# A change to a kernel

A Trainium2 kernel in raw Bass. Each change is traced through the code before it is run; then its result is given, and at the end why.

## The inputs

From the reference program:

~~~python
D_MODEL = 1024
BATCH = 1
SEQ = 512
DEPTH = 1
DEC_BATCH = 8
DEC_SEQ = 1
PAST_LEN = 2048
PAGE_SIZE = 128
HEAD_DIM = 64
D_MIX = D_MODEL
GROUP_W = D_MIX // 4
C_CONV = GROUP_W
H_NSA = GROUP_W // HEAD_DIM
H_MOBA = GROUP_W // HEAD_DIM
C_POOL = GROUP_W
CONV_W = 31
L_CMP = 32
CMP_STRIDE = 16
L_SEL = 64
N_SEL = 16
WINDOW = 512
MOBA_BLOCK = 256
MOBA_TOPK = 3
POOL_WINDOWS = (2, 4, 8, 16)
POOL_GROUPS = len(POOL_WINDOWS)
POOL_GW = C_POOL // POOL_GROUPS
POOL_MAX = max(POOL_WINDOWS)
D_FF = 4 * D_MODEL
ALPHA = (2 * DEPTH) ** 0.25
BETA = (8 * DEPTH) ** -0.25
LN_EPS = 1e-5
Q_CHUNK = 64
WIN_QBLOCK = 128
ATTN_SCALE = HEAD_DIM ** -0.5
N_CONV_IN = 2 * C_CONV
N_NSA_Q = H_NSA * HEAD_DIM
N_NSA_KV = 6 * HEAD_DIM
N_NSA_G = 3 * H_NSA
N_MOBA_IN = 3 * H_MOBA * HEAD_DIM
N_POOL_IN = C_POOL
N_IN = N_CONV_IN + N_NSA_Q + N_NSA_KV + N_NSA_G + N_MOBA_IN + N_POOL_IN
IN_SPLITS = tuple(int(s) for s in np.cumsum([N_CONV_IN, N_NSA_Q, N_NSA_KV, N_NSA_G, N_MOBA_IN]))
~~~

The reference program's inputs, by name, type and shape:

~~~text
x_prompt: float32 [1, 512, 1024]
x_sample: float32 [8, 1, 1024]
cache_moba_kv: float32 [1, 160, 128, 2, 4, 64]
cache_nsa_kv: float32 [1, 160, 128, 4, 64]
state_nsa_win: float32 [1, 8, 512, 2, 64]
state_conv: float32 [1, 8, 30, 256]
state_pool: float32 [1, 8, 15, 256]
page_table: int32 [8, 16]
w_in: float32 [1, 1024, 2188]
conv_dw: float32 [1, 31, 256]
conv_dw_b: float32 [1, 256]
conv_ln_g: float32 [1, 256]
conv_ln_b: float32 [1, 256]
conv_pw: float32 [1, 256, 256]
nsa_cmp_pos: float32 [1, 2, 32, 64]
nsa_cmp_w1: float32 [1, 2, 2048, 64]
nsa_cmp_w2: float32 [1, 2, 64, 64]
pool_w: float32 [1, 4, 64, 64]
pool_scale: float32 [1, 256]
w_out: float32 [1, 1024, 1024]
ln1_g: float32 [1, 1024]
ln1_b: float32 [1, 1024]
w_up: float32 [1, 1024, 4096]
w_down: float32 [1, 4096, 1024]
ln2_g: float32 [1, 1024]
ln2_b: float32 [1, 1024]
~~~

## The kernel

This version passes the check below. Parts that the changes do not touch are left out, as marked.

~~~python
import concourse.bass as bass
from concourse import mybir
from contextlib import ExitStack
import numpy as np
F32 = mybir.dt.float32
F32R = mybir.dt.float32r
I32 = mybir.dt.int32
ALU = mybir.AluOpType
ACT = mybir.ActivationFunctionType
AX = mybir.AxisListType
P = 128
D = 1024
KT = D // P
T, B = 512, 8
NT = T + B
HALF = NT // 2
H, HD = 4, 64
PAGE, PAGES = 128, 16
NPOOL = 160
NCHUNK = 128
NCMP = NCHUNK - 1
NCMP_P = T // 16 - 1
NSELB = 33
CW = 31
ALPHA = 2.0 ** 0.25
EPS = 1e-5
NEG = -1e30
FF = 4 * D
NG = 4
QT = T // P
S_CMP, S_Q, S_KSEL, S_KWIN, S_V, S_GATE, S_CA, S_CG, S_PO, S_MQ, S_MK, S_MV = 0, 1, 3, 4, 5, 6, 7, 9, 11, 13, 15, 17
NSLOT = 19
PANEL_SLOT = [S_CMP, S_CA, S_CA + 1, S_CG, S_CG + 1, S_Q, S_Q + 1, S_PO, S_PO + 1, S_MQ, S_MQ + 1,
              S_GATE, S_KSEL, S_V, S_MK, S_MK + 1, S_MV, S_MV + 1]
NSA_PANEL = PANEL_SLOT.index(S_Q + 1)
N_IN_PANELS = len(PANEL_SLOT)
GATE_PANEL = PANEL_SLOT.index(S_GATE)
NGATE = 12
ROW_SLOTS = [(S_GATE, S_KSEL, S_V, S_KWIN), (S_Q, S_Q + 1, S_MQ, S_MQ + 1), (S_MK, S_MK + 1, S_MV, S_MV + 1)]
MIX_SLOT = [S_CA, S_CA + 1, S_Q, S_Q + 1, S_MQ, S_MQ + 1, S_PO, S_PO + 1]
MIX_ORDER = [0, 1, 6, 7, 2, 3, 4, 5]
OUT0 = N_IN_PANELS
FFN = []
# ... lines 44 to 46 left out
N_PANELS = FF0 + len(FFN)
NRAW, NW = 3, 2
NCONSTS = 7
C_ID, C_CAUS, C_CMPM, C_COVER, C_DELTA, C_HM, C_INVC, C_INVW = 0, 128, 256, 380, 413, 421, 425, 457
NCONST = 459
V_DW, V_DWB, V_CG, V_CB, V_PS, V_G1, V_B1, V_G2, V_B2, V_POS, V_W2, V_PW, V_PO = (
    0, 62, 64, 66, 68, 70, 78, 86, 94, 102, 134, 198, 710)
NVEC = 966
UNITS = [(_k, _h, _i) for _i in range(QT) for _h in range(H) for _k in ("cmp", "sel", "win")]
UNITS += [("moba", _h, _i) for _i in range(QT) for _h in range(H)]
NU = len(UNITS)
NNSA = 3 * H * QT
GROUP = [u // 3 if u < NNSA else NNSA // 3 + u - NNSA for u in range(NU)]
NGROUP = GROUP[-1] + 1
FIRST = [u == 0 or GROUP[u] != GROUP[u - 1] for u in range(NU)]
LAST = [u == NU - 1 or GROUP[u] != GROUP[u + 1] for u in range(NU)]
MU = B * 4
LAG = 3
ATT_PANEL = 15
PAD = ("pad", 0)
PADS = (0, 0, 0, 0, 0)
PER_PANEL = 7
TAPS = [(k, t) for k in range(CW) for t in range(2)]
def timeline():
# ... lines 71 to 73 left out
    def panel(i, mid=()):
        out = []
        if i + 1 < N_PANELS and i + 1 != OUT0:
            out.append(("split", i + 1))
        if i + NRAW < N_PANELS and (i >= OUT0 or i + NRAW < OUT0):
            out.append(("load_panel", i + NRAW))
        out.append(("mm", i))
        out += list(mid)
        out.append(("evac", i))
        return out
    def spread(first, n, extras):
        out = []
        for q in range(n):
            out.append(("att", first + q))
            out += [s for s in extras[q * len(extras) // n:(q + 1) * len(extras) // n] if s != PAD]
        return out
    def pieces(i, first, n, extras):
        out = [s for s in panel(i) if s[0] not in ("mm", "evac")]
        q = 0
        for s in spread(first, n, extras):
            if s[0] == "att":
                out.append(("mm", i, q, n))
                q += 1
            out.append(s)
        return out + [("evac", i)]
# ... lines 99 to 101 left out
    att = 0
    M = lambda lo, hi: [s for u in range(lo, hi) for s in (("mu", u), ("mp", u - 1))]
# ... lines 104 to 163 left out
TL = timeline()
ACC = []
# ... lines 166 to 174 left out
PAIR = [1 if NACC0 <= n < NACC1 else n % 2 for n in range(len(ACC))]
ACC_NO = {k: n for n, k in enumerate(ACC)}
def reader(key):
    kind, n = key
    if kind == "mm":
        if OUT0 <= n < FF0 or (n >= FF0 and FFN[n - FF0][0] == "down"):
            return 1
        return 0
    return {"pool": 0, "cmean": 1, "cvar": 0, "cpw": 0}[kind]
def nread(key):
    r = reader(key)
    return sum(reader(k) == r for k in ACC[:ACC_NO[key] + 1])
USES = [[], [], [], []]
for _s in [s for s in TL if s[0] in ("zrow", "vrow", "csc", "ctr", "cimp", "win", "mu", "mp", "stat", "back", "spv", "mpv", "fin")]:
    _k, _n = _s
    _banks = {"csc": (0,), "ctr": (1,), "cimp": (0, 1), "win": (0, 1), "back": (0, 1), "fin": (0, 1)}.get(_k, ())
# ... lines 191 to 204 left out
def nth(bank, step):
    return USES[bank].index(step)
def build(nc, a, o):
    ctx = ExitStack()
    with ctx:
        def sem(name):
            return ctx.enter_context(nc.semaphore(name))
        at = [16512]
        def place(name, shape, dt=F32, offset=None):
            size = 4
            for s in shape[1:]:
                size *= s
            if offset is None:
                offset = at[0]
                at[0] += (size + 31) // 32 * 32
            return nc.alloc_sbuf_tensor_at(name, shape, dt, offset=offset)
# ... lines 221 to 230 left out
        zT = place("zT", [P, NSLOT, NT])
        o_a = at[0]
        w1 = place("w1", [P, 16, P])
        at[0] = o_a + 16384
# ... lines 235 to 239 left out
        PB = place("PB", [P, 2, T], F32, o_a + 16384)
        PT = place("PT", [P, 2, T], F32, o_a + 16384 + 4096)
# ... lines 242 to 244 left out
        WB = place("WB", [B, 13, P], F32, o_op + 2 * NT * 4)
# ... lines 246 to 260 left out
        OM = place("OM", [P, MU, HD], F32, o_a)
        kcT = place("kcT", [HD, B, P])
        Pwin = place("Pwin", [P, B, P], F32, at[0] - 4096)
        Vn = place("Vn", [P, 3, QT, P])
        zs = place("zs", [B, 12, P])
        cst = place("cst", [P, NCONST])
        vec = place("vec", [P, NVEC])
        QNa = place("QNa", [P, B, 32])
        QNb = place("QNb", [P, B, 32])
        QM = place("QM", [P, 2, B, 32])
        vc = place("vc", [P, B, HD])
        kcp = place("kcp", [P, 32])
        vcp = place("vcp", [P, HD])
# ... lines 274 to 279 left out
        gT = place("gT", [P, QT, NGATE])
# ... lines 281 to 286 left out
        ps_small = place("ps_small", [P, 32])
# ... lines 288 to 311 left out
        ident = cst[:, C_ID:C_ID + P]
# ... lines 313 to 317 left out
        psum = ctx.enter_context(nc.psum_tensor("psum", [P, 8, 512], F32))
        def acc(key):
            p = PAIR[ACC_NO[key]]
            return psum[:, 2 * p:2 * p + 2, :]
        def read(eng, key):
            eng.wait_ge(acc_read[reader(key)], nread(key))
        def bank_read(eng, k, step):
            eng.wait_ge(bfree[k], nth(k, step) + 1)
        raw_in = [sem(f"raw_in{i}") for i in range(NRAW)]
        xk_in = [sem(f"x_in{k}") for k in range(KT)]
# ... lines 328 to 342 left out
        ssel_mm, ssel_sub, ssel_exp = sem("ssel_mm"), sem("ssel_sub"), sem("ssel_exp")
        glu_done, conv_done = sem("glu_done"), sem("conv_done")
        zr_mm, zr_done, zc_mm, vn_done, gate_t, gate_done = sem("zr_mm"), sem("zr_done"), sem("zc_mm"), sem("vn_done"), sem("gate_t"), sem("gate_done")
        qk_done, max_done, exp_done, scaled, tr_done, pt_done, pv_done, o_done, r_done = (
            sem("qk_done"), sem("max_done"), sem("exp_done"), sem("scaled"), sem("tr_done"), sem("pt_done"),
            sem("pv_done"), sem("o_done"), sem("r_done"))
        pool_d, pool_mm, pool_done = sem("pool_d"), sem("pool_mm"), sem("pool_done")
        cm_mm, cd_done, csq_done, cv_mm, cstd, cn_done, cth, cact, cpw_mm, cpw_done = (
            sem("cm_mm"), sem("cd_done"), sem("csq_done"), sem("cv_mm"), sem("cstd"), sem("cn_done"), sem("cth"),
# ... lines 352 to 373 left out
            def load_panel(i):
                if i >= NRAW:
                    sp_.wait_ge(l_done, i - NRAW + 1)
                if OUT0 <= i < OUT0 + NRAW:
                    sp_.wait_ge(spv_mm, i - OUT0 + 1)
                dst = raw[:, i % NRAW, :]
                if i == GATE_PANEL:
                    sp_.dma_start(dst[:, 0:KT * NGATE], a["w_gate"]).then_inc(raw_in[i % NRAW], 16)
                else:
                    sp_.dma_start(dst, a["panels"][i - (i > GATE_PANEL)]).then_inc(raw_in[i % NRAW], 16)
            def pages(first, n):
                return nc.values_load_multi_w_load_instructions(
                    page_ids[0:1, first:first + n], [mybir.EngineType.SP])[1]
            def load_unit(q):
                for p, v in enumerate(pages(q * 4, 4)):
                    sp_.dma_start(moba_ring[q % 4][:, p, :],
                                  a["moba_pages"][bass.ds(v, 1)].rearrange("a p n -> (a p) n")).then_inc(moba_in[q % 4], 16)
# ... lines 391 to 480 left out
        def _(pe):
            mm = nc.tensor.matmul
            def acc_wait(key):
                n = ACC_NO[key]
                last = [m for m in range(n) if PAIR[m] == PAIR[n]]
                if last:
                    read(pe, ACC[last[-1]])
                if n >= NACC1 and n < NACC1 + 2:
                    for k in range(4):
                        pe.wait_ge(bfree[k], len(USES[k]))
            def panel(i, q=0, parts=1):
# ... lines 492 to 496 left out
                M = P
                if i < N_IN_PANELS:
                    xh, xl = opH, opL
                    if i == GATE_PANEL:
                        M = NGATE
# ... lines 502 to 530 left out
            def compress(rhs, n):
                for kv in range(2):
                    for r in range(8):
                        last = mm(psum[:, 4, kv * 256:kv * 256 + n], w1[:, kv * 8 + r, :], rhs(kv, r),
                                  start=(r == 0), stop=(r == 7))
                last.then_inc(cmp_mm, 1)
            def cmp_kv(idx, n):
                pe.wait_ge(hid_done, idx + 1)
                if idx:
                    pe.wait_ge(kc_done, idx)
                mm(psum[0:HD, 5, 0:n], vec[0:HD, V_W2:V_W2 + HD], hu[0:HD, 0, 0:n], start=True, stop=True)
                mm(psum[0:n, 5, 256:256 + HD], hu[HD:P, 0, 0:n], vec[HD:P, V_W2:V_W2 + HD], start=True, stop=True).then_inc(kv_mm, 1)
            def sel_scores(b):
                if b >= 2:
                    pe.wait_ge(ssel_sub, b - 1)
                for j in range(4):
                    half, pg = j // 2, j % 2
                    last = mm(psum[32 * j:32 * j + 32, 6 + b % 2, :], (QNa, QNb)[half][:, b, :],
                              nsa_ring[:, b % 2, pg * 8:pg * 8 + 8, P:192], start=True, stop=True, skip_group_check=True)
                last.then_inc(ssel_mm, 1)
            def qk(u):
                kind, h, i = UNITS[u]
                if u >= 2:
                    pe.wait_ge(exp_done, u - 1)
                elif u == 0:
                    pe.wait_ge(gate_t, 1)
                else:
                    pe.wait_ge(vn_done, 1)
                base = HD * (h % 2)
                n = NCMP_P if kind == "cmp" else P * (i + 1)
                if kind == "moba":
                    q, k = zT[base:base + HD, S_MQ + h // 2, i * P:(i + 1) * P], zT[base:base + HD, S_MK + h // 2, 0:n]
                else:
                    q = zT[base:base + HD, S_Q + h // 2, i * P:(i + 1) * P]
                    k = kcp[base:base + HD, 0:n] if kind == "cmp" else zT[base:base + HD, S_KSEL if kind == "sel" else S_KWIN, 0:n]
                mm(psum[:, 4 + u % 2, 0:n], q, k, start=True, stop=True).then_inc(qk_done, 1)
            def tr(u):
                kind, h, i = UNITS[u]
                pe.wait_ge(scaled, u + 1)
                if u:
                    pe.wait_ge(pt_done, u)
                if kind == "cmp":
                    nc.tensor.transpose(psum[0:NCMP_P, 6, 0:P], PB[:, u % 2, 0:NCMP_P], ident).then_inc(tr_done, 1)
                    return
                for j in range(i + 1):
                    last = nc.tensor.transpose(psum[:, 6, j * P:(j + 1) * P], PB[:, u % 2, j * P:(j + 1) * P], ident)
                last.then_inc(tr_done, 1)
            def pv(u):
                kind, h, i = UNITS[u]
                pe.wait_ge(pt_done, u + 1)
                if kind == "moba":
                    bank_read(pe, h // 2, ("vrow", h // 2))
                g = GROUP[u]
                if FIRST[u] and g >= 2:
                    pe.wait_ge(o_done, g - 1)
                base = HD * (h % 2)
                out = psum[base:base + HD, 7, 0:P]
                if kind == "cmp":
                    last = mm(out, vcp[0:NCMP_P, :], PT[0:NCMP_P, u % 2, 0:P], start=True, stop=False, skip_group_check=True)
                else:
                    src, off = {"sel": (0, 0), "win": (0, HD), "moba": (1 + h // 2, base)}[kind]
                    for j in range(i + 1):
                        last = mm(out, Vn[:, src, j, off:off + HD], PT[:, u % 2, j * P:(j + 1) * P],
                                  start=(FIRST[u] and j == 0), stop=(LAST[u] and j == i), skip_group_check=True)
                last.then_inc(pv_done, 1)
            def bank(k, step):
                n = nth(k, step)
                if n:
                    pe.wait_ge(bfree[k], n)
                else:
                    read(pe, ACC[max(m for m in range(NACC1) if PAIR[m] == k // 2)])
            for step in TL:
# ... lines 603 to 642 left out
                elif kind == "att":
                    if n < NU:
                        qk(n)
                    if 2 <= n < NU + 2:
                        tr(n - 2)
                    if n >= 3:
                        pv(n - 3)
                elif kind == "pool":
                    acc_wait(step)
                    pe.wait_ge(pool_d, n + 1)
                    for hf in range(2):
# ... lines 654 to 749 left out
                elif kind == "spv":
# ... lines 751 to 766 left out
                    V = selV[b]
# ... lines 768 to 800 left out
                elif kind == "mean":
                    k = part[0]
                    m = ("mm", (OUT0 if n == 0 else N_PANELS - KT) + k)
                    read(pe, m)
                    if n == 0 and k == 0:
                        pe.wait_ge(exp_done, NU)
                        pe.wait_ge(pt_done, NU)
                        pe.wait_ge(o_done, NGROUP)
                    for hf in range(2):
                        last = mm(psum[:, 4 + hf, 0:HALF], mean1024[:, :], xres[:, k, hf * HALF:(hf + 1) * HALF],
                                  start=(k == 0), stop=(k == KT - 1))
                    if k == KT - 1:
# ... lines 813 to 821 left out
        def _(act):
            fn = nc.scalar.activation
            steps = [0]
            def chain(ins):
                steps[0] += 1
                ins.then_inc(ach, 1)
                act.wait_ge(ach, steps[0])
            def zview(ap):
                return ap.rearrange("p (a b) -> p a b", a=2)
            up_no = 0
            for step in TL:
# ... lines 833 to 901 left out
                elif kind == "vrow":
                    act.wait_ge(zc_mm, n + 3)
                    fn(Vn[:, n + 1, :, :], psum[:, n % 2, :].rearrange("p (a b) -> p a b", a=QT), ACT.Copy).then_inc(bfree[n % 2], 1)
                elif kind == "selv" and n % 2 == 1:
                    if n == 1:
# ... lines 907 to 912 left out
                elif kind == "att":
                    if n < NU:
                        u = n
                        ukind, h, i = UNITS[u]
                        m = NCMP_P if ukind == "cmp" else P * (i + 1)
                        act.wait_ge(max_done, u + 1)
                        if u >= 2:
                            act.wait_ge(tr_done, u - 1)
                            act.wait_ge(r_done, u - 1)
                        fn(PB[:, u % 2, 0:m], psum[:, 4 + u % 2, 0:m], ACT.Exp, bias=ps_small[:, u % 2:u % 2 + 1],
                           accum_out=ps_small[:, 4 + u % 2:5 + u % 2]).then_inc(exp_done, 1)
                    if 2 <= n < NU + 2:
                        u = n - 2
                        ukind, h, i = UNITS[u]
                        act.wait_ge(tr_done, u + 1)
                        if u >= 2:
                            act.wait_ge(pv_done, u - 1)
                        if ukind == "cmp":
                            fn(PT[0:NCMP_P, u % 2, 0:P], psum[0:NCMP_P, 6, 0:P], ACT.Copy).then_inc(pt_done, 1)
                        else:
                            fn(PT[:, u % 2, 0:P * (i + 1)], psum[:, 6, 0:P * (i + 1)], ACT.Copy).then_inc(pt_done, 1)
                    if n >= 3 and LAST[n - 3]:
                        u = n - 3
                        ukind, h, i = UNITS[u]
                        base = HD * (h % 2)
                        slot = (S_MQ if ukind == "moba" else S_Q) + h // 2
                        act.wait_ge(pv_done, u + 1)
                        fn(zT[base:base + HD, slot, i * P:(i + 1) * P], psum[base:base + HD, 7, 0:P], ACT.Copy).then_inc(o_done, 1)
                elif kind == "pool":
                    act.wait_ge(pool_mm, n + 1)
                    act.wait_ge(out_early, 32)
# ... lines 944 to 955 left out
                elif kind == "cpw":
                    for m in range(2):
                        act.wait_ge(cpw_mm, m + 1)
                        fn(zview(zT[:, S_CA + m, :]), acc(("cpw", m))[:, :, 0:HALF], ACT.Copy, scale=0.5).then_inc(acc_read[0], 1)
                elif kind == "csc":
# ... lines 961 to 999 left out
                elif kind == "msplit":
                    if n == 0:
                        act.wait_ge(mm_done, N_IN_PANELS)
                        read(act, ACC[NACC1 - 1])
                    if n == 4:
                        act.wait_ge(o_done, NGROUP)
                        bank_read(act, 0, ("fin", 0))
                        bank_read(act, 1, ("fin", 0))
                    k = MIX_ORDER[n]
                    fn(opH[:, k, :], zT[:, MIX_SLOT[k], :], ACT.Copy).then_inc(mixh, 1)
                elif kind == "evac" and n >= FF0 and FFN[n - FF0][0] == "up":
# ... lines 1011 to 1017 left out
                    if m == 0 and g >= 2:
                        act.wait_ge(mm_done, FF0 + FFN.index(("down", g - 2, KT - 1)) + 1)
                    fn(hidH[g % 2][:, m, :], relu[:, up_no % 2, :], ACT.Square).then_inc(hidh_done, 1)
                    up_no += 1
# ... lines 1022 to 1037 left out
        def _(pool):
            steps = [0]
            def chain(ins):
                steps[0] += 1
                ins.then_inc(pch, 1)
                pool.wait_ge(pch, steps[0])
# ... lines 1044 to 1047 left out
            for kind, n, *part in TL:
                if kind == "pdiff":
# ... lines 1050 to 1057 left out
                    else:
                        pool.wait_ge(pool_mm, 1)
                    def double(dst, src, w):
                        copy(dst[:, 0:w], src[:, 0:w])
                        chain(tt(dst[:, w:T], src[:, w:T], src[:, 0:T - w], ALU.add))
# ... lines 1063 to 1076 left out
                            chain(tt(pb[rows, T:NT], pb[rows, T:NT], sp[rows, n, :, 15 - k], ALU.add))
                    chain(nc.gpsimd.tensor_scalar(pb[:, T:NT], pb[:, T:NT], cst[:, C_INVW + n:C_INVW + n + 1], None, ALU.mult))
                    tt(pb[:, :], pb[:, :], x, ALU.subtract).then_inc(pool_d, 1)
                if kind == "att" and 1 <= n <= NU:
                    u = n - 1
                    ukind, h, i = UNITS[u]
                    m = NCMP_P if ukind == "cmp" else P * (i + 1)
                    pool.wait_ge(r_done, u + 1)
                    nc.gpsimd.tensor_scalar(PB[:, u % 2, 0:m], PB[:, u % 2, 0:m], ps_small[:, 8 + u % 2:9 + u % 2], None, ALU.mult).then_inc(scaled, 1)
                elif kind == "ln" and n == 0:
                    for k in range(KT):
                        pool.wait_ge(vln, k + 1)
                        nc.gpsimd.tensor_scalar(xres[:, k, :], lnt[:, k % 4, :], vec[:, V_B1 + k:V_B1 + k + 1], None, ALU.add).then_inc(ln_n, 1)
                elif kind == "evac" and n >= FF0 and FFN[n - FF0][0] == "up":
                    read(pool, ("mm", n))
                    if up_no >= 2:
                        pool.wait_ge(hid_l_done, up_no - 1)
                    nc.gpsimd.tensor_tensor(hsq[:, up_no % 2, :], relu[:, up_no % 2, :], relu[:, up_no % 2, :], ALU.mult).then_inc(sq_done, 1)
                    up_no += 1
        @block.vector
        def _(dve):
            tt, ts, stt, red = nc.vector.tensor_tensor, nc.vector.tensor_scalar, nc.vector.scalar_tensor_tensor, nc.vector.tensor_reduce
            steps = [0]
            def chain(ins):
                steps[0] += 1
                ins.then_inc(vch, 1)
                dve.wait_ge(vch, steps[0])
            def zview(ap):
                return ap.rearrange("p (a b) -> p a b", a=2)
            def spread(ap, m):
                return ap.unsqueeze(len(ap.shape)).to_broadcast(list(ap.shape) + [m])
            def spread_at(ap, axis, m):
                shape = list(ap.shape)
                return ap.unsqueeze(axis).to_broadcast(shape[:axis] + [m] + shape[axis:])
            up_no = 0
            taps = 0
            for step in TL:
# ... lines 1114 to 1174 left out
                elif kind == "taps":
                    for k, t in TAPS[n[0]:n[1]]:
                        w = vec[:, V_DW + t * CW + k:V_DW + t * CW + k + 1]
                        if k == 0:
                            ts(yc[:, t, 0:T], zc[:, t, 0:T], w, vec[:, V_DWB + t:V_DWB + t + 1], ALU.mult, ALU.add).then_inc(vtap, 1)
                        else:
                            dve.wait_ge(vtap, taps - 1)
# ... lines 1182 to 1190 left out
                elif kind == "zcols":
                    dve.wait_ge(gate_t, 1)
                    ts(gT[:, :, :], gT[:, :, :], 0.5, 0.5, ALU.mult, ALU.add).then_inc(gate_done, 1)
                elif kind == "att":
                    if n < NU:
                        u = n
                        ukind, h, i = UNITS[u]
                        bk = psum[:, 4 + u % 2, :]
                        nm = ps_small[:, u % 2:u % 2 + 1]
                        dve.wait_ge(qk_done, u + 1)
                        if ukind == "cmp":
                            chain(tt(bk[:, 0:NCMP_P], bk[:, 0:NCMP_P], cst[:, C_CMPM + i * NCMP_P:C_CMPM + (i + 1) * NCMP_P], ALU.add))
                            if u >= 2:
                                dve.wait_ge(exp_done, u - 1)
                            chain(red(nm, bk[:, 0:NCMP_P], AX.X, ALU.max, negate=True))
                            ts(nm, nm, 1e20, None, ALU.min).then_inc(max_done, 1)
                        else:
                            m = P * (i + 1)
                            chain(tt(bk[:, m - P:m], bk[:, m - P:m], cst[:, C_CAUS:C_CAUS + P], ALU.add))
                            if u >= 2:
                                dve.wait_ge(exp_done, u - 1)
                            red(nm, bk[:, 0:m], AX.X, ALU.max, negate=True).then_inc(max_done, 1)
                    if 1 <= n <= NU:
                        u = n - 1
                        ukind, h, i = UNITS[u]
                        l, r = ps_small[:, 4 + u % 2:5 + u % 2], ps_small[:, 8 + u % 2:9 + u % 2]
                        dve.wait_ge(exp_done, u + 1)
                        if u >= 2:
                            dve.wait_ge(scaled, u - 1)
                        if ukind == "cmp":
                            chain(ts(l, l, 1e-30, None, ALU.max))
                        if ukind == "moba":
                            nc.vector.reciprocal(r, l).then_inc(r_done, 1)
                        else:
                            if u == 0:
                                dve.wait_ge(gate_done, 1)
                            c = {"cmp": 0, "sel": H, "win": 2 * H}[ukind] + h
                            chain(nc.vector.reciprocal(r, l))
                            ts(r, r, gT[:, i, c:c + 1], None, ALU.mult).then_inc(r_done, 1)
                elif kind == "cmean":
                    dve.wait_ge(cm_mm, 1)
                    for t in range(2):
# ... lines 1233 to 1243 left out
                elif kind == "csc":
                    dve.wait_ge(csc_mm, 1)
                    s = psum[:, 0, 0:2 * P].rearrange("p (c x) -> p c x", c=2)[:, :, 0:NCMP]
                    chain(red(nmC, s, AX.X, ALU.max, negate=True))
                    tt(Pc[:, :, 0:NCMP], s, spread(nmC, NCMP), ALU.add).then_inc(bfree[0], 1)
                    dve.wait_ge(csc_exp, 1)
                    chain(red(lC, Pc[:, :, 0:NCMP], AX.X, ALU.add))
# ... lines 1251 to 1298 left out
                elif kind == "stat":
                    NM, LL = eb[:, 0], eb[:, 1]
                    G4 = sm[:, 176:240].rearrange("p (h s) -> p h s", h=H)
                    dve.wait_ge(stat_mm, n + 1)
                    def seg(k, q):
                        return psum[0:B, k, q * P:(q + 1) * P].rearrange("p (j x) -> p j x", j=4)[:, :, 0:H]
# ... lines 1305 to 1326 left out
                elif kind == "own":
                    NM, LL = eb[:, 0], eb[:, 1]
# ... lines 1329 to 1339 left out
                elif kind == "comb":
                    NM, LL, E = eb[:, 0], eb[:, 1], eb[:, 2]
# ... lines 1342 to 1458 left out
                elif kind == "ln":
                    G = (V_G1, V_G2)[n]
# ... lines 1461 to 1479 left out
def layouts(x):
# ... lines 1481 to 1492 left out
        for s, base in ((S_MQ, 0), (S_MK, 256), (S_MV, 512)):
            cols[s + t] = r(mo + base + t * P)
    def panel(w, rows, c):
        return w[rows][:, c].reshape(KT, P, len(c)).transpose(1, 0, 2)
# ... lines 1497 to 1499 left out
    for kind, g, n in FFN:
# ... lines 1501 to 1510 left out
    win = x["state_nsa_win"][0]
# ... lines 1512 to 1516 left out
    def put(at, v, rows=slice(0, P)):
        v = np.asarray(v).reshape(v.shape[0], -1)
        vec[rows, at:at + v.shape[1]] = v
# ... lines 1520 to 1533 left out
        lo = HD * (g % 2)
        put(V_PO + g // 2 * P + lo, x["pool_w"][0, g], slice(lo, lo + HD))
    def rows(v):
        v = np.pad(v, ((0, 0), (0, 1), (0, 0)))
        return f(v.transpose(2, 0, 1).reshape(2, P, B, v.shape[1]).transpose(1, 0, 2, 3))
    cst = np.zeros((P, NCONST), np.float32)
    p_ = np.arange(P)
    cst[:, C_ID:C_ID + P] = np.eye(P)
    cst[:, C_CAUS:C_CAUS + P] = np.where(p_[None, :] <= p_[:, None], 0.0, NEG)
    for i in range(QT):
        last = 16 * np.arange(NCMP_P) + 31
        cst[:, C_CMPM + i * NCMP_P:C_CMPM + (i + 1) * NCMP_P] = np.where(last[None, :] <= (i * P + p_)[:, None], 0.0, NEG)
    j, s = np.arange(NCMP)[:, None], np.arange(NSELB)[None, :]
    cst[0:NCMP, C_COVER:C_COVER + NSELB] = (j * 16 < (s + 1) * 64) & (j * 16 + 32 > s * 64)
    cst[0:B, C_DELTA:C_DELTA + B] = np.eye(B)
# ... lines 1549 to 1567 left out
OUTS = {"y": (P, KT, NT), "z_cmp": (P, NT), "z_ksel": (HD, NT), "z_kwin": (HD, NT), "z_v": (P, NT), "z_moba": (P, 4, NT),
        "win_sample": (B, T, P), "conv_prompt": (P, 2, CW - 1), "conv_sample": (P, 2, B, CW),
        "pool_prompt": (P, 2, 15), "pool_sample": (P, 2, B, 16)}
def kernel(**inputs):
# ... lines 1572 to 1576 left out
    a = {k[3:]: nc.dram_tensor(k, v.shape, mybir.dt.from_np(v.dtype), kind="ExternalInput").ap() for k, v in arrays.items()}
    o = {k: nc.dram_tensor("out_" + k, s, F32, kind="ExternalOutput").ap() for k, s in OUTS.items()}
# ... lines 1579 to 1596 left out
~~~

## The check

Each version is built for the chip and then run in the instruction-level simulator with its race detector on. The run must end, and the outputs must be finite and agree with the reference within bounds. A version can fail by a data race, a semaphore race, a deadlock, NaN or inf, wrong values, a read of memory that it has not written, or a refusal by the build. The simulator fills memory that was never written with NaN and refuses most reads of bytes that still belong to an earlier tile.

## Change 1, to the kernel above

~~~diff
--- before.py
+++ after.py
@@ -4,6 +4,7 @@
 import numpy as np
 F32 = mybir.dt.float32
 F32R = mybir.dt.float32r
+BF16 = mybir.dt.bfloat16
 I32 = mybir.dt.int32
 ALU = mybir.AluOpType
 ACT = mybir.ActivationFunctionType
@@ -47,8 +48,9 @@
 N_PANELS = FF0 + len(FFN)
 NRAW, NW = 3, 2
 NCONSTS = 7
-C_ID, C_CAUS, C_CMPM, C_COVER, C_DELTA, C_HM, C_INVC, C_INVW = 0, 128, 256, 380, 413, 421, 425, 457
-NCONST = 459
+C_ID, C_MASK, C_COVER, C_DELTA, C_HM, C_INVC, C_INVW = 0, 128, 318, 351, 359, 363, 395
+NCONST = 397
+M_ID, M_CAUS, M_CMP = 0, 128, 256
 V_DW, V_DWB, V_CG, V_CB, V_PS, V_G1, V_B1, V_G2, V_B2, V_POS, V_W2, V_PW, V_PO = (
     0, 62, 64, 66, 68, 70, 78, 86, 94, 102, 134, 198, 710)
 NVEC = 966
@@ -60,8 +62,10 @@
 NGROUP = GROUP[-1] + 1
 FIRST = [u == 0 or GROUP[u] != GROUP[u - 1] for u in range(NU)]
 LAST = [u == NU - 1 or GROUP[u] != GROUP[u + 1] for u in range(NU)]
+NPAIR = NGROUP // 2
+PT_BY_DVE = ("sel", "moba")
 MU = B * 4
-LAG = 3
+LAG = 6
 ATT_PANEL = 15
 PAD = ("pad", 0)
 PADS = (0, 0, 0, 0, 0)
@@ -184,6 +188,15 @@
 def nread(key):
     r = reader(key)
     return sum(reader(k) == r for k in ACC[:ACC_NO[key] + 1])
+OTR_STEP = [u + 5 for u in range(NU) if LAST[u] and GROUP[u] % 2]
+def n_otr(step):
+    return sum(s <= step for s in OTR_STEP)
+def slot(g):
+    return g % 2 * 3 if g < NNSA // 3 else g % 4
+def slot_free(g):
+    return g - 1 if g < NNSA // 3 else max(NNSA // 3 - 1, g - 3)
+def npt(u, dve):
+    return sum((UNITS[v][0] in PT_BY_DVE) == dve for v in range(u + 1))
 USES = [[], [], [], []]
 for _s in [s for s in TL if s[0] in ("zrow", "vrow", "csc", "ctr", "cimp", "win", "mu", "mp", "stat", "back", "spv", "mpv", "fin")]:
     _k, _n = _s
@@ -264,7 +277,11 @@
         Vn = place("Vn", [P, 3, QT, P])
         zs = place("zs", [B, 12, P])
         cst = place("cst", [P, NCONST])
+        masks = cst[:, C_MASK:C_COVER].bitcast(BF16)
+        o_vec = at[0]
         vec = place("vec", [P, NVEC])
+        Oq = place("Oq", [P, 2, P], F32, o_vec + (V_PW + 2) * 4)
+        Ob = place("Ob", [P, 3, HD], F32, o_vec + (V_PW + 2) * 4 + 1024)
         QNa = place("QNa", [P, B, 32])
         QNb = place("QNb", [P, B, 32])
         QM = place("QM", [P, 2, B, 32])
@@ -321,6 +338,25 @@
             return psum[:, 2 * p:2 * p + 2, :]
         def read(eng, key):
             eng.wait_ge(acc_read[reader(key)], nread(key))
+        def pt_ready(eng, u):
+            dve = UNITS[u][0] in PT_BY_DVE
+            eng.wait_ge(pt_done[dve], npt(u, dve))
+        def pt_copied(eng):
+            for dve in (False, True):
+                eng.wait_ge(pt_done[dve], npt(NU - 1, dve))
+        def probs(u):
+            kind, h, i = UNITS[u]
+            if kind == "cmp":
+                return PT[0:NCMP_P, u % 2, 0:P], psum[0:NCMP_P, 6, 0:P]
+            return PT[:, u % 2, 0:P * (i + 1)], psum[:, 6, 0:P * (i + 1)]
+        def head_out(g, n=3):
+            return psum[:, 7, 0:n * HD]
+        def sums(g, n=3):
+            at_ = 4 + slot(g)
+            return ps_small[:, at_:at_ + n]
+        def ratios(g, n=3):
+            at_ = 10 + slot(g)
+            return ps_small[:, at_:at_ + n]
         def bank_read(eng, k, step):
             eng.wait_ge(bfree[k], nth(k, step) + 1)
         raw_in = [sem(f"raw_in{i}") for i in range(NRAW)]
@@ -343,9 +379,10 @@
         ssel_mm, ssel_sub, ssel_exp = sem("ssel_mm"), sem("ssel_sub"), sem("ssel_exp")
         glu_done, conv_done = sem("glu_done"), sem("conv_done")
         zr_mm, zr_done, zc_mm, vn_done, gate_t, gate_done = sem("zr_mm"), sem("zr_done"), sem("zc_mm"), sem("vn_done"), sem("gate_t"), sem("gate_done")
-        qk_done, max_done, exp_done, scaled, tr_done, pt_done, pv_done, o_done, r_done = (
-            sem("qk_done"), sem("max_done"), sem("exp_done"), sem("scaled"), sem("tr_done"), sem("pt_done"),
-            sem("pv_done"), sem("o_done"), sem("r_done"))
+        qk_done, max_done, exp_done, tr_done, pv_done, o_mul, o_done, otr_done, ot_done, r_done = (
+            sem("qk_done"), sem("max_done"), sem("exp_done"), sem("tr_done"), sem("pv_done"), sem("o_mul"), sem("o_done"),
+            sem("otr_done"), sem("ot_done"), sem("r_done"))
+        pt_done = [sem("pt_by_scalar"), sem("pt_by_vector")]
         pool_d, pool_mm, pool_done = sem("pool_d"), sem("pool_mm"), sem("pool_done")
         cm_mm, cd_done, csq_done, cv_mm, cstd, cn_done, cth, cact, cpw_mm, cpw_done = (
             sem("cm_mm"), sem("cd_done"), sem("csq_done"), sem("cv_mm"), sem("cstd"), sem("cn_done"), sem("cth"),
@@ -563,12 +600,17 @@
                 else:
                     q = zT[base:base + HD, S_Q + h // 2, i * P:(i + 1) * P]
                     k = kcp[base:base + HD, 0:n] if kind == "cmp" else zT[base:base + HD, S_KSEL if kind == "sel" else S_KWIN, 0:n]
-                mm(psum[:, 4 + u % 2, 0:n], q, k, start=True, stop=True).then_inc(qk_done, 1)
+                mm(psum[:, 4 + u % 2, 0:n], q, k, start=True, stop=False, skip_group_check=True)
+                if kind == "cmp":
+                    mask, lo = masks[:, M_CMP + i * NCMP_P:M_CMP + (i + 1) * NCMP_P], 0
+                else:
+                    mask, lo = masks[:, M_CAUS:M_CAUS + P], n - P
+                mm(psum[:, 4 + u % 2, lo:n], masks[:, M_ID:M_ID + P], mask, start=False, stop=True, skip_group_check=True).then_inc(qk_done, 1)
             def tr(u):
                 kind, h, i = UNITS[u]
-                pe.wait_ge(scaled, u + 1)
+                pe.wait_ge(exp_done, u + 1)
                 if u:
-                    pe.wait_ge(pt_done, u)
+                    pt_ready(pe, u - 1)
                 if kind == "cmp":
                     nc.tensor.transpose(psum[0:NCMP_P, 6, 0:P], PB[:, u % 2, 0:NCMP_P], ident).then_inc(tr_done, 1)
                     return
@@ -577,22 +619,29 @@
                 last.then_inc(tr_done, 1)
             def pv(u):
                 kind, h, i = UNITS[u]
-                pe.wait_ge(pt_done, u + 1)
+                pt_ready(pe, u)
                 if kind == "moba":
                     bank_read(pe, h // 2, ("vrow", h // 2))
                 g = GROUP[u]
-                if FIRST[u] and g >= 2:
-                    pe.wait_ge(o_done, g - 1)
-                base = HD * (h % 2)
-                out = psum[base:base + HD, 7, 0:P]
+                if FIRST[u] and g:
+                    pe.wait_ge(*((o_mul, g) if g <= NNSA // 3 else (o_done, g)))
+                if n_otr(u + 2):
+                    pe.wait_ge(ot_done, n_otr(u + 2))
+                q = {"sel": 1, "win": 2}.get(kind, 0)
+                out = head_out(g)[:, q * HD:(q + 1) * HD]
                 if kind == "cmp":
-                    last = mm(out, vcp[0:NCMP_P, :], PT[0:NCMP_P, u % 2, 0:P], start=True, stop=False, skip_group_check=True)
+                    last = mm(out, PT[0:NCMP_P, u % 2, 0:P], vcp[0:NCMP_P, :], start=True, stop=True, skip_group_check=True)
                 else:
-                    src, off = {"sel": (0, 0), "win": (0, HD), "moba": (1 + h // 2, base)}[kind]
+                    src, off = {"sel": (0, 0), "win": (0, HD), "moba": (1 + h // 2, HD * (h % 2))}[kind]
                     for j in range(i + 1):
-                        last = mm(out, Vn[:, src, j, off:off + HD], PT[:, u % 2, j * P:(j + 1) * P],
-                                  start=(FIRST[u] and j == 0), stop=(LAST[u] and j == i), skip_group_check=True)
+                        last = mm(out, PT[:, u % 2, j * P:(j + 1) * P], Vn[:, src, j, off:off + HD],
+                                  start=(j == 0), stop=(j == i), skip_group_check=True)
                 last.then_inc(pv_done, 1)
+            def o_tr(p):
+                pe.wait_ge(o_done, 2 * p + 2)
+                if p:
+                    pe.wait_ge(ot_done, p)
+                nc.tensor.transpose(psum[:, 7, 6 * HD:8 * HD], Oq[:, p % 2, :], ident).then_inc(otr_done, 1)
             def bank(k, step):
                 n = nth(k, step)
                 if n:
@@ -645,8 +694,10 @@
                         qk(n)
                     if 2 <= n < NU + 2:
                         tr(n - 2)
-                    if n >= 3:
+                    if 3 <= n < NU + 3:
                         pv(n - 3)
+                    if n in OTR_STEP:
+                        o_tr(OTR_STEP.index(n))
                 elif kind == "pool":
                     acc_wait(step)
                     pe.wait_ge(pool_d, n + 1)
@@ -804,8 +855,9 @@
                     read(pe, m)
                     if n == 0 and k == 0:
                         pe.wait_ge(exp_done, NU)
-                        pe.wait_ge(pt_done, NU)
+                        pt_copied(pe)
                         pe.wait_ge(o_done, NGROUP)
+                        pe.wait_ge(ot_done, NPAIR)
                     for hf in range(2):
                         last = mm(psum[:, 4 + hf, 0:HALF], mean1024[:, :], xres[:, k, hf * HALF:(hf + 1) * HALF],
                                   start=(k == 0), stop=(k == KT - 1))
@@ -916,28 +968,26 @@
                         ukind, h, i = UNITS[u]
                         m = NCMP_P if ukind == "cmp" else P * (i + 1)
                         act.wait_ge(max_done, u + 1)
+                        g = GROUP[u]
                         if u >= 2:
                             act.wait_ge(tr_done, u - 1)
-                            act.wait_ge(r_done, u - 1)
+                        if FIRST[u] and g >= 2:
+                            act.wait_ge(r_done, slot_free(g))
+                        q = {"sel": 1, "win": 2}.get(ukind, 0)
                         fn(PB[:, u % 2, 0:m], psum[:, 4 + u % 2, 0:m], ACT.Exp, bias=ps_small[:, u % 2:u % 2 + 1],
-                           accum_out=ps_small[:, 4 + u % 2:5 + u % 2]).then_inc(exp_done, 1)
-                    if 2 <= n < NU + 2:
+                           accum_out=sums(g)[:, q:q + 1]).then_inc(exp_done, 1)
+                    if 2 <= n < NU + 2 and UNITS[n - 2][0] not in PT_BY_DVE:
                         u = n - 2
-                        ukind, h, i = UNITS[u]
                         act.wait_ge(tr_done, u + 1)
                         if u >= 2:
                             act.wait_ge(pv_done, u - 1)
-                        if ukind == "cmp":
-                            fn(PT[0:NCMP_P, u % 2, 0:P], psum[0:NCMP_P, 6, 0:P], ACT.Copy).then_inc(pt_done, 1)
-                        else:
-                            fn(PT[:, u % 2, 0:P * (i + 1)], psum[:, 6, 0:P * (i + 1)], ACT.Copy).then_inc(pt_done, 1)
-                    if n >= 3 and LAST[n - 3]:
-                        u = n - 3
-                        ukind, h, i = UNITS[u]
-                        base = HD * (h % 2)
-                        slot = (S_MQ if ukind == "moba" else S_Q) + h // 2
-                        act.wait_ge(pv_done, u + 1)
-                        fn(zT[base:base + HD, slot, i * P:(i + 1) * P], psum[base:base + HD, 7, 0:P], ACT.Copy).then_inc(o_done, 1)
+                        dst, src = probs(u)
+                        fn(dst, src, ACT.Copy).then_inc(pt_done[0], 1)
+                    if n in OTR_STEP:
+                        p = OTR_STEP.index(n)
+                        ukind, h, i = UNITS[n - 5]
+                        act.wait_ge(otr_done, p + 1)
+                        fn(zT[:, (S_MQ if ukind == "moba" else S_Q) + h // 2, i * P:(i + 1) * P], psum[:, 7, 6 * HD:8 * HD], ACT.Copy).then_inc(ot_done, 1)
                 elif kind == "pool":
                     act.wait_ge(pool_mm, n + 1)
                     act.wait_ge(out_early, 32)
@@ -1002,7 +1052,7 @@
                         act.wait_ge(mm_done, N_IN_PANELS)
                         read(act, ACC[NACC1 - 1])
                     if n == 4:
-                        act.wait_ge(o_done, NGROUP)
+                        act.wait_ge(ot_done, NPAIR)
                         bank_read(act, 0, ("fin", 0))
                         bank_read(act, 1, ("fin", 0))
                     k = MIX_ORDER[n]
@@ -1077,13 +1127,7 @@
                             chain(tt(pb[rows, T:NT], pb[rows, T:NT], sp[rows, n, :, 15 - k], ALU.add))
                     chain(nc.gpsimd.tensor_scalar(pb[:, T:NT], pb[:, T:NT], cst[:, C_INVW + n:C_INVW + n + 1], None, ALU.mult))
                     tt(pb[:, :], pb[:, :], x, ALU.subtract).then_inc(pool_d, 1)
-                if kind == "att" and 1 <= n <= NU:
-                    u = n - 1
-                    ukind, h, i = UNITS[u]
-                    m = NCMP_P if ukind == "cmp" else P * (i + 1)
-                    pool.wait_ge(r_done, u + 1)
-                    nc.gpsimd.tensor_scalar(PB[:, u % 2, 0:m], PB[:, u % 2, 0:m], ps_small[:, 8 + u % 2:9 + u % 2], None, ALU.mult).then_inc(scaled, 1)
-                elif kind == "ln" and n == 0:
+                if kind == "ln" and n == 0:
                     for k in range(KT):
                         pool.wait_ge(vln, k + 1)
                         nc.gpsimd.tensor_scalar(xres[:, k, :], lnt[:, k % 4, :], vec[:, V_B1 + k:V_B1 + k + 1], None, ALU.add).then_inc(ln_n, 1)
@@ -1192,41 +1236,64 @@
                     dve.wait_ge(gate_t, 1)
                     ts(gT[:, :, :], gT[:, :, :], 0.5, 0.5, ALU.mult, ALU.add).then_inc(gate_done, 1)
                 elif kind == "att":
+                    if n >= 4 and n - 4 < NU and LAST[n - 4]:
+                        g = GROUP[n - 4]
+                        ukind, h, i = UNITS[n - 4]
+                        dve.wait_ge(pv_done, n - 3)
+                        if n_otr(n - 1):
+                            dve.wait_ge(ot_done, n_otr(n - 1))
+                        dve.wait_ge(r_done, g + 1)
+                        if g == 0:
+                            dve.wait_ge(cpw_mm, 2)
+                        if ukind == "moba":
+                            dve.wait_ge(otr_done, g // 2 - 1)
+                            ts(Oq[:, g // 2 % 2, g % 2 * HD:(g % 2 + 1) * HD], head_out(g, 1), ratios(g, 1), None, ALU.mult).then_inc(o_done, 1)
+                        else:
+                            if g:
+                                dve.wait_ge(o_done, g)
+                            tt(Ob[:, :, :], head_out(g).rearrange("p (k d) -> p k d", k=3), spread(ratios(g), HD), ALU.mult).then_inc(o_mul, 1)
                     if n < NU:
                         u = n
                         ukind, h, i = UNITS[u]
                         bk = psum[:, 4 + u % 2, :]
                         nm = ps_small[:, u % 2:u % 2 + 1]
                         dve.wait_ge(qk_done, u + 1)
-                        if ukind == "cmp":
-                            chain(tt(bk[:, 0:NCMP_P], bk[:, 0:NCMP_P], cst[:, C_CMPM + i * NCMP_P:C_CMPM + (i + 1) * NCMP_P], ALU.add))
-                            if u >= 2:
-                                dve.wait_ge(exp_done, u - 1)
-                            chain(red(nm, bk[:, 0:NCMP_P], AX.X, ALU.max, negate=True))
+                        m = NCMP_P if ukind == "cmp" else P * (i + 1)
+                        if u >= 2:
+                            dve.wait_ge(exp_done, u - 1)
+                        if ukind == "cmp" and i == 0:
+                            chain(red(nm, bk[:, 0:m], AX.X, ALU.max, negate=True))
                             ts(nm, nm, 1e20, None, ALU.min).then_inc(max_done, 1)
                         else:
-                            m = P * (i + 1)
-                            chain(tt(bk[:, m - P:m], bk[:, m - P:m], cst[:, C_CAUS:C_CAUS + P], ALU.add))
-                            if u >= 2:
-                                dve.wait_ge(exp_done, u - 1)
                             red(nm, bk[:, 0:m], AX.X, ALU.max, negate=True).then_inc(max_done, 1)
-                    if 1 <= n <= NU:
-                        u = n - 1
-                        ukind, h, i = UNITS[u]
-                        l, r = ps_small[:, 4 + u % 2:5 + u % 2], ps_small[:, 8 + u % 2:9 + u % 2]
-                        dve.wait_ge(exp_done, u + 1)
+                    if 2 <= n < NU + 2 and UNITS[n - 2][0] in PT_BY_DVE:
+                        u = n - 2
+                        dve.wait_ge(tr_done, u + 1)
                         if u >= 2:
-                            dve.wait_ge(scaled, u - 1)
-                        if ukind == "cmp":
-                            chain(ts(l, l, 1e-30, None, ALU.max))
+                            dve.wait_ge(pv_done, u - 1)
+                        dst, src = probs(u)
+                        nc.vector.tensor_copy(dst, src).then_inc(pt_done[1], 1)
+                    if 1 <= n <= NU and LAST[n - 1]:
+                        g = GROUP[n - 1]
+                        ukind, h, i = UNITS[n - 1]
+                        dve.wait_ge(exp_done, n)
+                        if g >= 2:
+                            dve.wait_ge(o_done, slot_free(g))
                         if ukind == "moba":
-                            nc.vector.reciprocal(r, l).then_inc(r_done, 1)
+                            nc.vector.reciprocal(ratios(g, 1), sums(g, 1)).then_inc(r_done, 1)
                         else:
-                            if u == 0:
+                            if g == 0:
                                 dve.wait_ge(gate_done, 1)
-                            c = {"cmp": 0, "sel": H, "win": 2 * H}[ukind] + h
-                            chain(nc.vector.reciprocal(r, l))
-                            ts(r, r, gT[:, i, c:c + 1], None, ALU.mult).then_inc(r_done, 1)
+                            if i == 0:
+                                chain(ts(sums(g, 1), sums(g, 1), 1e-30, None, ALU.max))
+                            chain(nc.vector.reciprocal(ratios(g), sums(g)))
+                            tt(ratios(g), ratios(g), gT[:, i, h:NGATE:H], ALU.mult).then_inc(r_done, 1)
+                    if n >= 4 and n - 4 < NU and LAST[n - 4] and n - 4 < NNSA:
+                        g = GROUP[n - 4]
+                        dve.wait_ge(o_mul, g + 1)
+                        if g >= 4:
+                            dve.wait_ge(otr_done, g // 2 - 1)
+                        red(Oq[:, g // 2 % 2, g % 2 * HD:(g % 2 + 1) * HD], Ob[:, :, :].rearrange("p k d -> p d k"), AX.X, ALU.add).then_inc(o_done, 1)
                 elif kind == "cmean":
                     dve.wait_ge(cm_mm, 1)
                     for t in range(2):
@@ -1539,10 +1606,11 @@
     cst = np.zeros((P, NCONST), np.float32)
     p_ = np.arange(P)
     cst[:, C_ID:C_ID + P] = np.eye(P)
-    cst[:, C_CAUS:C_CAUS + P] = np.where(p_[None, :] <= p_[:, None], 0.0, NEG)
-    for i in range(QT):
-        last = 16 * np.arange(NCMP_P) + 31
-        cst[:, C_CMPM + i * NCMP_P:C_CMPM + (i + 1) * NCMP_P] = np.where(last[None, :] <= (i * P + p_)[:, None], 0.0, NEG)
+    last = 16 * np.arange(NCMP_P) + 31
+    masks = [np.eye(P), np.where(p_[None, :] <= p_[:, None], 0.0, NEG)]
+    masks += [np.where(last[None, :] <= (i * P + p_)[:, None], 0.0, NEG) for i in range(QT)]
+    high = (np.concatenate(masks, 1).astype(np.float32).view(np.uint32) >> 16).astype(np.uint16)
+    cst[:, C_MASK:C_COVER] = np.ascontiguousarray(high).view(np.float32)
     j, s = np.arange(NCMP)[:, None], np.arange(NSELB)[None, :]
     cst[0:NCMP, C_COVER:C_COVER + NSELB] = (j * 16 < (s + 1) * 64) & (j * 16 + 32 > s * 64)
     cst[0:B, C_DELTA:C_DELTA + B] = np.eye(B)
~~~

### Trace

**Step 1. Hunks in order.**
- Constants: `BF16`. Masks go packed at `C_MASK` 128..318, `NCONST` 459→397. `NPAIR` = 16, `PT_BY_DVE`, `LAG` 3→6.
- Helpers: `OTR_STEP`, `n_otr`, `slot`, `slot_free`, `npt`.
- SBUF: `masks` is a bf16 view of `cst`; `Oq` and `Ob` lie inside `vec` from `V_PW + 2`.
- Semaphores: `scaled` goes; `o_mul`, `otr_done`, `ot_done` come; `pt_done` becomes a pair.
- PE: `qk` adds a mask matmul (banks 4/5), `tr` waits `exp_done`, `pv` swaps operands (bank 7, columns 0..191), and `o_tr` writes bank 7, columns 384..511.
- `mean` and `msplit` gain `ot_done` waits.
- ACT: new sum slots, only "cmp"/"win" PT copies, and the pair copy to `zT`.
- Pool: scaling removed.
- DVE: head products, "sel"/"moba" copies, grouped reciprocals, and a reduce to `Oq`.
- Host: masks packed from high halves.

**Step 2. Mask layout.** The masks hold 128 + 128 + 4·31 = 380 bf16 values, which is 190 fp32 columns, so 128 + 190 = 318. Then 318+33 = 351, +8 = 359, +4 = 363, +32 = 395, +2 = 397. On the host, 380 uint16 values viewed as float32 give 190 columns. Truncated -1e30 stays finite. The cmp mask can start at an odd bf16 index; the Trainium skill's SBUF page requires only element alignment. The layout agrees.

**Step 3. Mask arithmetic.** `masks[:, M_ID:M_ID + P]` is the identity, so the product is the mask with query rows on partitions. For "win", i = 2, n = 384 and lo = 256, the diagonal block. The first matmul has `start=True` on 0:n and the second `start=False` inside it, so it adds. Only the second increments `qk_done`. Does removing the clamp for i ≥ 1 matter? From row 128, the first window ending at 31 is visible; at i = 0 the min with 1e20 and the 1e-30 clamp remain. Fully masked rows give 0 probabilities and 0 output times a finite ratio.

**Step 4. Banks 4 and 5.** `qk(u)` waits `exp_done` ≥ u-1, covering `exp(u-2)`. DVE's maximum waits `qk_done`, and exp waits `max_done`. The removed in-place DVE add leaves no gap. For odd heads the K=64 product starts at partition 64 while the mask uses all rows; these are not two disjoint row tiles of one mode, which is the collision the skill records.

**Step 5. PB, PT, bank 6.** The removed Pool wait went with its scaling. `tr(u)` now waits `exp_done` ≥ u+1 and `pt_ready(u-1)`. For u = 1 (sel) it waits the ACT count 1; for u = 2 (win) the DVE count 1; for u = 63 (moba) `npt(62, True)` = 16+15 = 31. Each wait chains onto the previous transpose. PT reuse waits `pv_done` ≥ u-1, so an ACT copy and a DVE copy into one half are separated by `pv(u-2)`. `exp(u)` waits `tr_done` ≥ u-1 before overwriting PB.

**Step 6. Orientation.** `PT` has keys on partitions and queries on columns; as stationary operand with V moving it gives [128, 64]. Every column section closes before another starts, so `start=True` clearing the whole bank's bits loses no partial sum.

**Step 7. Bank 7 against DVE.** `OTR_STEP` is 10, 16, …, 52, then 54, …, 68. NSA group 0: DVE at step 6 waits `pv_done` ≥ 3; PE's `pv(3)` waits `o_mul` ≥ 1. Group 16 waits `o_mul` ≥ 16, group 17 `o_done` ≥ 17. Can `o_tr` at step 54 meet DVE's read of group 18 (u = 50, step 54)? `n_otr(53)` does not cover step 54. But PE runs `pv(51)` first, which waits `o_done` ≥ 19, hence group 18's read. At step 52 `pv(49)` waits for group 16 likewise. At 68 no later group exists.

**Step 8. Bank 7 against ACT.** The pair copy follows `otr_done`. At the next step `pv` and the DVE head both wait `ot_done` with `n_otr` one step back. Step 53: `pv(50)` waits `n_otr(52)` = 8, and DVE uses the same. ACT's read is closed on both sides.

**Step 9. Small slots.** NSA sums alternate 4..6 and 7..9, ratios 10..12 and 13..15. Group 16 reuses column 4 after group 14: `slot_free` = 15. Group 19 reuses column 7 of group 15: max(15, 16) = 16. Group 20 reuses group 16's after count 17. ACT uses these values on `r_done`, DVE on `o_done`. `h:NGATE:H` picks h, 4+h, 8+h, matching cmp, sel, win.

**Step 10. Ob and Oq.** The product waits `o_done` ≥ g before overwriting `Ob`; the reduce waits `o_mul` ≥ g+1. Oq half for group 4 waits `otr_done` ≥ 1; group 18 waits ≥ 8, given at step 52. `o_tr(p)` waits `o_done` ≥ 2p+2, so both halves are written. Transposed, even heads land on partitions 0..63 and odd on 64..127 of slot h//2. The q columns of both heads were consumed before. All new operands start at partition 0, and each product has one PSUM input.

**Step 11. Overlay on `vec`.** `Oq` covers columns 200..455 and `Ob` 456..647, below `V_PO` at 710. The byte offset 800 is a multiple of 32. The pointwise weights die after cpw, and `dve.wait_ge(cpw_mm, 2)` precedes the first write. Could this wait be circular? PE at att step 6 waits `o_mul` ≥ 1, so the cpw step must stand before it in `TL`. The timeline lines are left out; no printed line shows a cycle.

**Step 12. Other cycles.** DVE's head at step n needs `pv(n-4)` from PE step n-1, its own earlier ratios and older ACT copies. `pv(n-3)` needs that head or step n-1 copies, and for moba the vrow copy. The last DVE head is step 67 and the last `o_tr` 68; LAG 6 leaves room if the range is `NU + LAG`, a line left out. DVE's self-wait for group 19 at step 52 needs `o_done` ≥ 16, given at step 51.

**Step 13. Exit.** `msplit` 4 waits `ot_done` ≥ 16, the last pair copy to `zT`. `mean` waits both copy counts (ACT 32, DVE 32), `o_done` and `ot_done`.

**Step 14. Weighing.** No printed line yields a fault. The riskiest access is DVE's bank 7 read beside `o_tr` in the moba units, closed by `pv`'s `o_done` wait. The remaining doubt is the unseen cpw position, which would give a deadlock if late. The forecast is a pass.

Verdict before the run: it passes the check (chance of passing: 72 in 100).

### Result

The version passed the check. It also gave the right result on a Trainium2 chip.

## Why change 1 passed

A near version failed with a data race:

~~~text
PsumBankConflict: PSUM bank conflict (core 0): DVE READ(psum) and the earlier PE WRITE(psum) both use PSUM bank 7, partitions 0-31, and nothing orders them: the earlier instruction is PE instruction #1093 and engine DVE is only synchronized with PE instructions through #1092.
Prior Instruction I-3999 :  PE Matmult wait:S[pt_by_scalar]>=3 out=[dt.float32@psum_set+3776:[[4096, 128], [1, 64]]] in=[dt.float32@vcp_103_set:[[64, 31], [1, 64]], dt.float32@PT_62_set+512:[[1024, 31], [1, 128]]] start_tensor_calc=True stop_tensor_calc=True tile_size=(32, 128) tile_position=(0, 0)  update:S[pv_done]++1
[cut]
~~~

From that version to this one (the hunks that bear on the fault; 6 others are left out):

~~~diff
--- before.py
+++ after.py
@@ -344,9 +351,11 @@
             return PT[:, u % 2, 0:P * (i + 1)], psum[:, 6, 0:P * (i + 1)]
         def head_out(g, n=3):
-            return psum[:, 7, g % 2 * 3 * HD:(g % 2 * 3 + n) * HD]
+            return psum[:, 7, 0:n * HD]
         def sums(g, n=3):
-            return ps_small[:, 4 + g % 2 * 3:4 + g % 2 * 3 + n]
+            at_ = 4 + slot(g)
+            return ps_small[:, at_:at_ + n]
         def ratios(g, n=3):
-            return ps_small[:, 10 + g % 2 * 3:10 + g % 2 * 3 + n]
+            at_ = 10 + slot(g)
+            return ps_small[:, at_:at_ + n]
         def bank_read(eng, k, step):
             eng.wait_ge(bfree[k], nth(k, step) + 1)
@@ -615,6 +624,8 @@
                     bank_read(pe, h // 2, ("vrow", h // 2))
                 g = GROUP[u]
-                if FIRST[u] and g >= 2:
-                    pe.wait_ge(o_done, g - 1)
+                if FIRST[u] and g:
+                    pe.wait_ge(*((o_mul, g) if g <= NNSA // 3 else (o_done, g)))
+                if n_otr(u + 2):
+                    pe.wait_ge(ot_done, n_otr(u + 2))
                 q = {"sel": 1, "win": 2}.get(kind, 0)
                 out = head_out(g)[:, q * HD:(q + 1) * HD]
@@ -1226,4 +1237,20 @@
                     ts(gT[:, :, :], gT[:, :, :], 0.5, 0.5, ALU.mult, ALU.add).then_inc(gate_done, 1)
                 elif kind == "att":
+                    if n >= 4 and n - 4 < NU and LAST[n - 4]:
+                        g = GROUP[n - 4]
+                        ukind, h, i = UNITS[n - 4]
+                        dve.wait_ge(pv_done, n - 3)
+                        if n_otr(n - 1):
+                            dve.wait_ge(ot_done, n_otr(n - 1))
+                        dve.wait_ge(r_done, g + 1)
+                        if g == 0:
+                            dve.wait_ge(cpw_mm, 2)
+                        if ukind == "moba":
+                            dve.wait_ge(otr_done, g // 2 - 1)
+                            ts(Oq[:, g // 2 % 2, g % 2 * HD:(g % 2 + 1) * HD], head_out(g, 1), ratios(g, 1), None, ALU.mult).then_inc(o_done, 1)
+                        else:
+                            if g:
+                                dve.wait_ge(o_done, g)
+                            tt(Ob[:, :, :], head_out(g).rearrange("p (k d) -> p k d", k=3), spread(ratios(g), HD), ALU.mult).then_inc(o_mul, 1)
                     if n < NU:
                         u = n
@@ -1262,22 +1289,10 @@
                             chain(nc.vector.reciprocal(ratios(g), sums(g)))
                             tt(ratios(g), ratios(g), gT[:, i, h:NGATE:H], ALU.mult).then_inc(r_done, 1)
-                    if n >= 4 and n - 4 < NU and LAST[n - 4]:
+                    if n >= 4 and n - 4 < NU and LAST[n - 4] and n - 4 < NNSA:
                         g = GROUP[n - 4]
-                        ukind, h, i = UNITS[n - 4]
-                        dve.wait_ge(pv_done, n - 3)
-                        dve.wait_ge(r_done, g + 1)
-                        if g == 0:
-                            dve.wait_ge(cpw_mm, 2)
+                        dve.wait_ge(o_mul, g + 1)
                         if g >= 4:
                             dve.wait_ge(otr_done, g // 2 - 1)
-                        dst = Oq[:, g // 2 % 2, g % 2 * HD:(g % 2 + 1) * HD]
-                        if ukind == "moba":
-                            ts(dst, head_out(g, 1), ratios(g, 1), None, ALU.mult).then_inc(o_done, 1)
-                        else:
-                            if g:
-                                dve.wait_ge(o_done, g)
-                            tt(Ob[:, :, :], head_out(g).rearrange("p (k d) -> p k d", k=3), spread(ratios(g), HD), ALU.mult).then_inc(o_mul, 1)
-                            dve.wait_ge(o_mul, g + 1)
-                            red(dst, Ob[:, :, :].rearrange("p k d -> p d k"), AX.X, ALU.add).then_inc(o_done, 1)
+                        red(Oq[:, g // 2 % 2, g % 2 * HD:(g % 2 + 1) * HD], Ob[:, :, :].rearrange("p k d -> p d k"), AX.X, ALU.add).then_inc(o_done, 1)
                 elif kind == "cmean":
                     dve.wait_ge(cm_mm, 1)
~~~

The place most likely to break is the handover of PSUM bank 7 from DVE's read of one group to PE's first write of the next.

In the near version `head_out` alternated by `g % 2 * 3 * HD`, and `pv` waited only `if FIRST[u] and g >= 2` for `o_done` ≥ g-1. The message's PE write goes to element 3776 = 7·512 + 192, with `pt_by_scalar` ≥ 3 and K = 31. That is the cmp unit u = 3, the first of group 1, and no `o_done` wait applied to it. DVE's group 0 read had waited `pv_done` ≥ 3, which covers u = 0 to 2. The columns were disjoint, but the bank and quadrant were the same, and nothing ordered the pair. DVE's group 0 read is the likely partner; its instruction is cut from the message.

This version adds `if FIRST[u] and g:` with `pe.wait_ge(*((o_mul, g) if g <= NNSA // 3 else (o_done, g)))`. `pv(3)` therefore waits for `o_mul` ≥ 1, the increment on that DVE read itself. All groups can now share columns 0 to 191.

The deciding rule is a collision per bank and quadrant, not per address. The PSUM page of the Trainium skill states it, and the message agrees.

The trace in hindsight. The forecast was right. Step 7 decided it: "NSA group 0: DVE at step 6 waits `pv_done` ≥ 3; PE's `pv(3)` waits `o_mul` ≥ 1" is the very handover the near version lacked. Step 14 gave the moba units as the riskiest place, while the near run failed at groups 0 and 1.

The recounts agree: 16 pair transposes, copy counts 32 and 32, `slot_free` of 15, 16 and 17.

Step 11 left the position of cpw open, and step 12 guessed the range `NU + LAG`; the passing run shows that neither stops this version.

To carry over. When successive accumulator groups share one PSUM bank and quadrant, check that a wait before the next group's first TensorE write covers the other engine's read of the previous group, from the second group on. Disjoint columns do not replace that wait.
